# A change to a kernel

A Trainium2 kernel in Tile. Each change is traced through the code before it is run; then its result is given, and at the end why.

## The inputs

From the reference program:

~~~python
D_MODEL = 1024
BATCH = 1
SEQ = 1024
DEPTH = 1
MEM_LEN = 256
N_HEADS_MLA = 8
QK_NOPE_DIM = 64
QK_ROPE_DIM = 32
QK_HEAD_DIM = QK_NOPE_DIM + QK_ROPE_DIM
V_HEAD_DIM = 64
Q_LORA_RANK = 3 * D_MODEL // 8
KV_LORA_RANK = D_MODEL // 4
MLA_WIDTH = N_HEADS_MLA * V_HEAD_DIM
CONV_WIDTH = D_MODEL // 2
CONV_K = 3
N_HEADS_MEM = 4
MEM_HEAD_DIM = 128
MEM_WIDTH = N_HEADS_MEM * MEM_HEAD_DIM
N_BRANCH = 3
ROPE_BASE = 10000.0
Q_BLOCK = 128
EPS = 1e-6
IN_SIZES = (Q_LORA_RANK, KV_LORA_RANK, QK_ROPE_DIM,
            CONV_WIDTH, CONV_WIDTH, CONV_WIDTH,
            MEM_WIDTH,
            MLA_WIDTH, CONV_WIDTH, MEM_WIDTH,
            N_BRANCH * D_MODEL)
IN_WIDTH = sum(IN_SIZES)
kernel_name = 'hybrid_mla_shortconv_memxattn_encoder'
_drawn_inputs = setup_inputs
def setup_inputs(seed: int = 0) -> dict:
    key = jax.random.key(seed)
    ks = jax.random.split(key, 24)
    def nrm(k, shape, scale):
        return jax.random.normal(k, shape, jnp.float32) * scale
    def gain(k, shape):
        return 1.0 + 0.1 * jax.random.normal(k, shape, jnp.float32)
    x = nrm(ks[0], (BATCH, SEQ, D_MODEL), 1.0)
    mem = nrm(ks[1], (BATCH, MEM_LEN, D_MODEL), 1.0)
    offset = jax.random.randint(ks[2], (BATCH, 1), 0, 1024, dtype=jnp.int32)
    positions = jnp.arange(SEQ, dtype=jnp.int32)[None, :] + offset
    return {
        'x': x,
        'mem': mem,
        'positions': positions,
        'norm_g': gain(ks[3], (DEPTH, D_MODEL)),
        'w_in': nrm(ks[4], (DEPTH, D_MODEL, IN_WIDTH), D_MODEL ** -0.5),
        'b_gate': nrm(ks[5], (DEPTH, N_BRANCH * D_MODEL), 0.1),
        'q_norm_g': gain(ks[6], (DEPTH, Q_LORA_RANK)),
        'w_uq': nrm(ks[7], (DEPTH, Q_LORA_RANK, N_HEADS_MLA * QK_HEAD_DIM), Q_LORA_RANK ** -0.5),
        'kv_norm_g': gain(ks[8], (DEPTH, KV_LORA_RANK)),
        'w_ukv': nrm(ks[9], (DEPTH, KV_LORA_RANK, N_HEADS_MLA * (QK_NOPE_DIM + V_HEAD_DIM)), KV_LORA_RANK ** -0.5),
        'q_head_g': gain(ks[10], (DEPTH, QK_HEAD_DIM)),
        'k_head_g': gain(ks[11], (DEPTH, QK_HEAD_DIM)),
        'conv_w': nrm(ks[12], (DEPTH, CONV_K, CONV_WIDTH), CONV_K ** -0.5),
        'conv_b': nrm(ks[13], (DEPTH, CONV_WIDTH), 0.1),
        'mem_norm_g': gain(ks[14], (DEPTH, D_MODEL)),
        'w_mkv': nrm(ks[15], (DEPTH, D_MODEL, 2 * MEM_WIDTH), D_MODEL ** -0.5),
        'mem_q_g': gain(ks[16], (DEPTH, MEM_HEAD_DIM)),
        'mem_k_g': gain(ks[17], (DEPTH, MEM_HEAD_DIM)),
        'w_br_attn': nrm(ks[18], (DEPTH, MLA_WIDTH, D_MODEL), MLA_WIDTH ** -0.5),
        'w_br_conv': nrm(ks[19], (DEPTH, CONV_WIDTH, D_MODEL), CONV_WIDTH ** -0.5),
        'w_br_mem': nrm(ks[20], (DEPTH, MEM_WIDTH, D_MODEL), MEM_WIDTH ** -0.5),
        'w_out': nrm(ks[21], (DEPTH, D_MODEL, D_MODEL), D_MODEL ** -0.5),
    }
def setup_inputs(seed=0):
    import zlib
    import numpy as np
    out = dict(_drawn_inputs(seed))
    spreads = {}
    factors = {'b_gate': 4.716,
     'q_norm_g': 8.0,
     'kv_norm_g': 8.0,
     'q_head_g': 8.0,
     'k_head_g': 8.0,
     'mem_norm_g': 8.0,
     'mem_q_g': 8.0,
     'mem_k_g': 8.0,
     'conv_b': 6.672}
    for name, (base, spread) in spreads.items():
        noise = np.random.default_rng([zlib.crc32(name.encode()), seed]).standard_normal(out[name].shape)
        drawn = base * np.exp(spread * noise) if base else spread * noise
        out[name] = __import__('jax').numpy.asarray(drawn.astype(out[name].dtype))
    for name, factor in factors.items():
        out[name] = (out[name] * factor).astype(out[name].dtype)
    return out
~~~

## The kernel

This version passes the check below. Parts that the changes do not touch are left out, as marked.

~~~python
from contextlib import ExitStack
import numpy as np
import concourse.bass as bass
import concourse.tile as tile
from concourse import mybir
from concourse.masks import make_identity
F32 = mybir.dt.float32
F32R = mybir.dt.float32r
I32 = mybir.dt.int32
U16 = mybir.dt.uint16
AF = mybir.ActivationFunctionType
ALU = mybir.AluOpType
AX = mybir.AxisListType
PSUM = bass.MemoryType.PSUM
P = 128
LATE = (0, 1.5, 1.2)
RB = (1,30,46)
BP, BT, BW, BPP = 1,1,1,2
LQ, LT, LO = 1,1,0
MT = (16,16,16)
MP = (8,8,8)
LO_N = (3,1)
XB = 4
WE = "PPVPVPVP"
PD = [(0,0,0,0,0)]+[(0,0,0,0,0)]*2+[(9,9,9,9,9)]*5
PULLS = [0] * 8 + [60]
S = 1024
D = 1024
TB = S // P
KT = D // P
M = 256
H = 8
DN, DR, DH, DV = 64, 32, 96, 64
QL, KL = 384, 256
HM, DM = 4, 128
EPS = 1e-6
MAGIC = 12582912.0
NB = 256
def _turn_parts():
    from fractions import Fraction
    two_pi = Fraction("6.28318530717958647692528676655900576839433879875021164194988918461563281257241799725606965068")
    rest = 1 / two_pi
    parts = []
    for i in range(5):
        unit = Fraction(1, 2 ** (14 + 12 * i))
        q = rest / unit
        n = q.numerator // q.denominator
        parts.append(float(n * unit))
        rest -= n * unit
    return parts
def _halves(t, x):
    t = t.bitcast(U16)
    if len(t.shape) == 2:
        return t.rearrange("p (c h) -> p h c", h=2)[:, x]
    return t.rearrange("p a (c h) -> p h a c", h=2)[:, x]
def step(gen, n=10 ** 9):
    for _, _ in zip(range(n), gen):
        pass
class K:
    def __init__(self, tc, a):
        self.tc = tc
        self.nc = tc.nc
        self.a = a
    def split(self, raw, hi, lo, eng="P", eng_lo=None):
        nc = self.nc
        eng_lo = eng_lo or eng
        if eng == "P":
            nc.gpsimd.tensor_scalar(out=hi, in0=raw, scalar1=1.0, scalar2=1.0, op0=ALU.mult, op1=ALU.mult)
        elif eng == "A":
            nc.scalar.copy(hi, raw)
        else:
            nc.vector.tensor_copy(hi, raw)
        e = nc.gpsimd if eng_lo == "P" else nc.vector
        e.tensor_tensor(out=lo, in0=raw, in1=hi.bitcast(F32), op=ALU.subtract)
    def planes(self, src, pl, plt):
        n = pl.shape[-1]
        for x in range(2):
            self.nc.vector.tensor_copy(pl[:, x], _halves(src, x))
            self.turned = self.nc.sync.dma_start_transpose(plt[:, x], pl[:, x]).ins
    def words(self, out, plt):
        for x in range(2):
            self.nc.scalar.copy(_halves(out, x), plt[:, x])
    def evac(self, ps, hi, lo, scale=None):
        nc = self.nc
        if scale is None:
            nc.scalar.copy(hi, ps)
            nc.vector.tensor_tensor(out=lo, in0=ps, in1=hi.bitcast(F32), op=ALU.subtract)
        else:
            nc.scalar.activation(out=hi, in_=ps, func=AF.Copy, scale=scale)
            nc.vector.scalar_tensor_tensor(out=lo, in0=ps, scalar=scale, in1=hi.bitcast(F32), op0=ALU.mult, op1=ALU.subtract)
    def rstd(self, out, ssq, n):
        nc = self.nc
        k = ssq.shape[-1]
        nc.vector.tensor_scalar(out=out, in0=ssq, scalar1=1.0 / n, scalar2=EPS, op0=ALU.mult, op1=ALU.add)
        nc.gpsimd.tensor_tensor(out=out, in0=out, in1=self.nhalf[:, :k], op=ALU.pow)
    def mm3(self, out, lh, ll, rh, rl, f, e):
        mm = self.nc.tensor.matmul
        mm(out, lh, rh, start=f, stop=False)
        mm(out, lh, rl, start=False, stop=False)
        mm(out, ll, rh, start=False, stop=e)
    def pool(self, st, name, bufs=1, side="left", **k):
        return st.enter_context(self.tc.tile_pool(name=name, bufs=bufs, side=side, reuse_waits="tile", **k))
    def psum(self, st, name):
        return st.enter_context(self.tc.tile_pool(name=name, bufs=1, space=PSUM, reuse_waits="tile"))
    def run(self):
        tc, nc, a = self.tc, self.nc, self.a
        with ExitStack() as st:
            const = self.pool(st, "const")
            dram = st.enter_context(tc.tile_pool(name="dram", bufs=1, space=bass.MemoryType.DRAM))
            self.const = const
            self.ident = const.tile([P, P], F32, name="ident")
            make_identity(nc, self.ident)
            self.nhalf = const.tile([P, 8], F32, name="nhalf")
            nc.gpsimd.memset(self.nhalf, -0.5)
            nc.scalar.activation(out=const.tile([P, 8], F32, name="warm"), in_=self.nhalf, func=AF.Sin)
            sm = self.small = const.tile([P, 132], F32, name="small")
            self.gc, self.bg = sm[:, 0:8], sm[:, 8:32]
            self.cw = sm[:, 32:48].rearrange("p (c k) -> p c k", k=4)
            self.mg, self.hg = sm[:, 48:50], sm[:DH, 50:52]
            d = self.d = {}
            d["r"] = dram.tile([8, P, 3, S], F32, name="d_r")
            for n in ("ga", "gm"):
                d[n] = dram.tile([P, 4, S], F32, name="d_" + n)
            for n in ("oc", "om", "oa"):
                for x in "hl":
                    d[n + x] = dram.tile([P, 4, S], F32, name="d_%s%s" % (n, x))
            for n in "qk":
                d[n] = dram.tile([H, DH, 2, S], F32, name="d_" + n)
            d["v"] = dram.tile([P, TB, H, 2 * DV], F32, name="d_v")
            self.st = st
            self.s_o = st.enter_context(ExitStack())
            with ExitStack() as s2:
                sh = st.enter_context(ExitStack())
                hp = self.pool(sh, "hT")
                self.hh = hp.tile([P, KT, S], F32R, name="hh")
                self.hl = hp.tile([P, KT, S], F32R, name="hl")
# ... lines 137 to 139 left out
    def rope_tables(self, pool, pos, big, big2):
        nc, a, v = self.nc, self.a, self.nc.vector
        sh = [P, TB, 16]
        self.tabs = pool.tile([P, 2, 2, TB, 2, 16], F32, name="tabs")
        inv = self.small[:, 52:68]
        gr = self.small[:, 68:132].rearrange("p (i d) -> p i d", d=DR)
        gs = pool.tile([P, 2, DR], F32, name="gs")
        v.tensor_scalar_mul(gs[:, :, :16], gr[:, :, 16:], -1.0)
        v.tensor_copy(gs[:, :, 16:], gr[:, :, :16])
        posf = pool.tile([P, TB], F32, name="posf")
# ... lines 150 to 166 left out
        for i, part in enumerate(reversed(_turn_parts())):
# ... lines 168 to 170 left out
            yield
            v.scalar_tensor_tensor(out=f_ if i == 0 else n_, in0=h_, scalar=part, in1=n_, op0=ALU.mult, op1=ALU.subtract)
            yield
            if i:
# ... lines 175 to 195 left out
        sn, cs = hi, lo
        nc.scalar.activation(out=sn, in_=t, func=AF.Sin)
        nc.scalar.activation(out=cs, in_=n, func=AF.Sin)
        for i in range(2):
            for j, (tr, g) in enumerate(((cs, gr), (sn, gs))):
                v.tensor_tensor(out=self.tabs[:, i, j], in0=tr.unsqueeze(2).broadcast_to([P, TB, 2, 16]),
                                in1=g[:, i].rearrange("p (a b) -> p a b", a=2).unsqueeze(1).broadcast_to([P, TB, 2, 16]), op=ALU.mult)
                yield
    def phase1(self, sr):
        tc, nc, a, d = self.tc, self.nc, self.a, self.d
        v, gp = nc.vector, nc.gpsimd
        with ExitStack() as st:
            wk = self.pool(st, "wk0")
            sl = st.enter_context(ExitStack())
            wlp = self.pool(sl, "wlat", side="right")
            xp = self.pool(sl, "xp", side="right")
            s_ps = sl.enter_context(ExitStack())
            ps = self.psum(s_ps, "ps0")
            man = sl.enter_context(ExitStack())
            man.enter_context(tc.manual_schedule(engines={mybir.EngineType.PE}))
            gl = wlp.tile([P, QL + KL], F32, name="gl")
            wh = wlp.tile([P, KT, 672], F32R, name="wh")
            wl = wlp.tile([P, KT, 672], F32R, name="wl")
            X, HN, LT, KN, QN = {}, {}, {}, {}, {}
            def load_x1(tb):
                X[tb] = xp.tile([P, D], F32, name="raw", bufs=XB),
                nc.sync.dma_start(X[tb][0], a["x"][tb * P:(tb + 1) * P, :])
            def load_x2(tb):
                X[tb] += xp.tile([P, KT, P], F32, name="raw", bufs=XB),
                nc.sync.dma_start(X[tb][1], a["xt"][tb])
            def load_x(tb):
                load_x1(tb)
                load_x2(tb)
            def stA1(tb):
                x = X[tb][0]
                st1 = wk.tile([P, 2], F32, name="st1", bufs=3)
                nc.scalar.activation(out=x, in_=x, func=AF.Square, accum_out=st1[:, 0:1])
                self.rstd(st1[:, 1:2], st1[:, 0:1], D)
                rb = ps.tile([P, 4, P], F32, name="tr", bufs=2)[:, 0, :]
                nc.tensor.transpose(rb, st1[:, 1:2].broadcast_to([P, P]), self.ident)
                X[tb] += rb,
            def stA(tb, n=2):
                ts = slice(tb * P, (tb + 1) * P)
                if len(X[tb]) == 2:
                    stA1(tb)
                _, xt, rb = X.pop(tb)
                for g in range(n):
                    ks = range(g * KT // n, (g + 1) * KT // n)
                    c = slice(ks[0], ks[-1] + 1)
                    for kt in ks:
                        v.scalar_tensor_tensor(out=xt[:, kt, :], in0=xt[:, kt, :], scalar=self.gc[:, kt:kt + 1], in1=rb, op0=ALU.mult, op1=ALU.mult)
                    self.split(xt[:, c], self.hh[:, c, ts], self.hl[:, c, ts], "A", "V")
            def stB(*tbs, rb={}):
                acc = {}
                for tb in tbs:
                    t = [ps.tile([P, 512], F32, name=n, bufs=3) for n in ("pq", "pk")]
                    acc[tb] = t[0][:, :QL], t[1][:, :KL + DR]
                seq = [(kt + LATE[i] + 1.6 * (tb != tbs[0]), kt, i, tb) for kt in range(KT) for i in range(3) for tb in tbs]
                seq = [x[1:] for x in (sorted(seq) if len(tbs) > 1 else seq)]
                n = {tb: 0 for tb in tbs}
                for i, (kt, t, tb) in enumerate(seq):
                    if i in rb:
                        rb[i]()
                    ts = slice(tb * P, (tb + 1) * P)
                    lhs = (self.hl if t == 2 else self.hh)[:, kt, ts]
                    w = (wl if t == 1 else wh)[:, kt]
                    n[tb] += 1
                    for o, c in zip(acc[tb], (slice(0, QL), slice(QL, 672))):
                        nc.tensor.matmul(o, lhs, w[:, c], start=n[tb] == 1, stop=n[tb] == 3 * KT)
                for tb in tbs:
                    finB(tb, *acc[tb])
            def finB(tb, pq, pk):
                kro = wk.tile([P, 4, DR], F32, name="kro", bufs=TB)
                kp = kro[:, 0, :]
                nc.scalar.copy(kp, pk[:, KL:])
                s = wk.tile([P, 5], F32, name="st2", bufs=TB)
                ls = wk.tile([P, QL + KL], F32, name="ls", bufs=TB - 1)
                nc.scalar.activation(out=ls[:, :QL], in_=pq, func=AF.Square, scale=QL ** -0.5, accum_out=s[:, 0:1])
                nc.scalar.activation(out=ls[:, QL:], in_=pk[:, :KL], func=AF.Square, scale=KL ** -0.5, accum_out=s[:, 1:2])
                nc.scalar.activation(out=kro[:, 1, :], in_=kp, func=AF.Square, accum_out=s[:, 4:5])
                self.rstd(s[:, 2:4], s[:, 0:2], 1.0)
                v.scalar_tensor_tensor(out=ls[:, :QL], in0=pq, scalar=s[:, 2:3], in1=gl[:, :QL], op0=ALU.mult, op1=ALU.mult)
                v.scalar_tensor_tensor(out=ls[:, QL:], in0=pk[:, :KL], scalar=s[:, 3:4], in1=gl[:, QL:], op0=ALU.mult, op1=ALU.mult)
                HN[tb] = (ls, kro, s[:, 4:5])
            def stC(tb):
                ls = HN[tb][0]
                hi = wk.tile([P, 5, P], F32R, name="lath", bufs=2)
                lo = wk.tile([P, 5, P], F32R, name="latl", bufs=2)
                for c0, n in ((0, 3), (3, 2)):
                    tr = ps.tile([P, 4, P], F32, name="tr", bufs=2)
                    for j in range(n):
                        nc.tensor.transpose(tr[:, j, :], ls[:, (c0 + j) * P:(c0 + j + 1) * P], self.ident)
                    self.evac(tr[:, :n, :], hi[:, c0:c0 + n, :], lo[:, c0:c0 + n, :])
                LT[tb] = (hi, lo)
            def stD(tb):
                hi, lo = LT.pop(tb)
                _, kro, spe = HN.pop(tb)
                kp = kro[:, 0, :]
                tabs = self.tabs
# ... lines 295 to 298 left out
                pv = ps.tile([P, 4, 2, DV], F32, name="mm", bufs=3)
                for k in range(2):
                    self.mm3(pv, hi[:, 3 + k, :], lo[:, 3 + k, :], wkh[:, k, 512:], wkl[:, k, 512:], k == 0, k == 1)
                vst = wd.tile([P, 4, 4, DV], F32R, name="vst")
# ... lines 303 to 305 left out
                pk = ps.tile([P, H, DN], F32, name="mm", bufs=3)
                for k in range(2):
                    self.mm3(pk, hi[:, 3 + k, :], lo[:, 3 + k, :], wkh[:, k, :512], wkl[:, k, :512], k == 0, k == 1)
                kn = KN[tb] = wd.tile([P, H, DH], F32, name="kn")
                sq = wd.tile([P, H, DN], F32, name="sq")
                nc.scalar.activation(out=sq, in_=pk, func=AF.Square)
                s = wd.tile([P, 2 * H], F32, name="kst", bufs=2)
                v.tensor_reduce(out=s[:, :H], in_=sq, axis=AX.X, op=ALU.add)
                v.tensor_scalar_add(s[:, :H], s[:, :H], spe)
                self.rstd(s[:, H:], s[:, :H], DH)
                v.tensor_tensor(out=kn[:, :, :DN], in0=pk, in1=s[:, H:].unsqueeze(2).broadcast_to([P, H, DN]), op=ALU.mult)
                v.tensor_tensor(out=kn[:, :, DN:], in0=kro[:, 3, :].unsqueeze(1).broadcast_to([P, H, DR]),
                                 in1=s[:, H:].unsqueeze(2).broadcast_to([P, H, DR]), op=ALU.mult)
                self.pull(PD[tb][1])
                qn = QN[tb] = wd.tile([P, H, DH], F32, name="qn")
                s = wd.tile([P, 2 * H], F32, name="qst", bufs=2)
                pqs = []
                for g in range(2):
                    pq = ps.tile([P, 4, DH], F32, name="mm", bufs=3)
                    pqs.append(pq)
                    for k in range(3):
                        self.mm3(pq, hi[:, k, :], lo[:, k, :], wqh[:, k, g * 384:(g + 1) * 384], wql[:, k, g * 384:(g + 1) * 384], k == 0, k == 2)
                    hs = slice(4 * g, 4 * g + 4)
                    sq = wd.tile([P, H, DN], F32, name="sq").rearrange("p a b -> p (a b)")[:, :4 * DH].rearrange("p (a b) -> p a b", b=DH)
                    nc.scalar.activation(out=sq, in_=pq, func=AF.Square)
                    rs = slice(H + 4 * g, H + 4 * g + 4)
                    v.tensor_reduce(out=s[:, hs], in_=sq, axis=AX.X, op=ALU.add)
                    self.rstd(s[:, rs], s[:, hs], DH)
                    self.pull(PD[tb][2 + g])
                    v.tensor_tensor(out=qn[:, hs, :], in0=pq, in1=s[:, rs].unsqueeze(2).broadcast_to([P, 4, DH]), op=ALU.mult)
                rb = wd.tile([P, H, DN], F32, name="sq")[:, :, :DR]
                tab = lambda i, j: self.tabs[:, 0, i, tb, j, :].unsqueeze(1).broadcast_to([P, H, 16])
                gp.tensor_tensor(out=rb[:, :, :16], in0=qn[:, :, DN + 16:], in1=tab(1, 0), op=ALU.mult)
                gp.tensor_tensor(out=rb[:, :, 16:], in0=qn[:, :, DN:DN + 16], in1=tab(1, 1), op=ALU.mult)
                gp.tensor_tensor(out=qn[:, :, DN:], in0=qn[:, :, DN:],
                                 in1=self.tabs[:, 0, 0, tb].rearrange("p a b -> p (a b)").unsqueeze(1).broadcast_to([P, H, DR]), op=ALU.mult)
                gp.tensor_tensor(out=qn[:, :, DN:], in0=qn[:, :, DN:], in1=rb, op=ALU.add)
            def stE(tb):
                for N, n in ((KN, "k"), (QN, "q")):
                    src, pl = N[tb], self.pl[n]
                    t = N[tb] = wd.tile([P, 2, H, P], U16, name="plt", bufs=1)
                    for x in range(2):
                        v.tensor_copy(pl[:, x, :, :DH], _halves(src, x))
                        nc.sync.dma_start_transpose(t[:, x], pl[:, x].rearrange("p a b -> p (a b)"))
            def stF(tb):
                ts = slice(tb * P, (tb + 1) * P)
                for src, dst, i in ((KN.pop(tb), d["k"], 1), (QN.pop(tb), d["q"], 0)):
                    for g in range(2):
                        hs = slice(4 * g, 4 * g + 4)
                        w = wd.tile([DH, 4, P], F32, name="pw", bufs=2)
                        for x in range(2):
                            nc.scalar.copy(_halves(w, x), src[:DH, x, hs])
                        t = wd.tile([DH, 4, 2, P], F32R, name="qkt", bufs=2)
                        self.evac(w, t[:, :, 0, :], t[:, :, 1, :], self.hg[:, i:i + 1])
                        for x in range(2):
                            nc.sync.dma_start(dst[4 * g:4 * g + 4, :, x, ts].rearrange("h d s -> d h s"), t[:, :, x, :].bitcast(F32))
            s_stg = st.enter_context(ExitStack())
            stg = self.pool(s_stg, "stg")
            def load_w(kt):
                raw = stg.tile([P, 672], F32, name="sw", bufs=KT)
                nc.sync.dma_start(raw, a["w_lat"][:, kt, :])
                return raw
            warm = ps.tile([P, 4, P], F32, name="tr", bufs=2)
            for i in range(24):
                nc.tensor.transpose(warm[:, i % 4, :], self.ident, self.ident)
            raws = []
            load_x1(0)
            load_x2(0)
            nc.sync.dma_start(self.small, a["small"])
            raws.append(load_w(0))
            load_x1(1)
            raws.append(load_w(1))
            load_x2(1)
            raws.append(load_w(2))
            raws.append(load_w(3))
            raws.append(load_w(4))
            raws.append(load_w(5))
            raws.append(load_w(6))
            raws.append(load_w(7))
            pos = wk.tile([P, TB], I32, name="pos")
            nc.sync.dma_start(pos, a["positions"])
            nc.sync.dma_start(gl, a["lat_g"].partition_broadcast(P))
            load_x(2)
            stA(0, 4)
            for kt in range(KT):
                self.split(raws[kt], wh[:, kt, :], wl[:, kt, :], "A", WE[kt])
            load_x(3)
            stB(0, 1, rb={RB[0]: lambda: stA(1, 4), RB[1]: lambda: stA(2), RB[2]: lambda: stA(3)})
            for t in range(2, TB):
                if t + 2 < TB:
                    load_x(t + 2)
                    stB(t, rb={12: lambda: stA(t + 2)})
                else:
                    stB(t)
                if t == 4:
                    big = xp.tile([P, D], F32, name="raw", bufs=XB)
                    step(self.rope_tables(wk, pos, big[:, :768], big[:, 768:]))
                if t == 2:
                    s_stg.close()
                    wp = self.pool(st, "wu")
                    wkh = wp.tile([P, 2, 1024], F32R, name="wkh")
                    wkl = wp.tile([P, 2, 1024], F32R, name="wkl")
                    wqh = wp.tile([P, 3, 768], F32R, name="wuqh")
                    wql = wp.tile([P, 3, 768], F32R, name="wuql")
                    up = [(a["w_ukv"], wkh, wkl, k) for k in range(2)] + [(a["w_uq"], wqh, wql, k) for k in range(3)]
                if t >= TB - 5 + 0 and up:
                    src, h_, l_, k = up.pop(0)
                    n = src.shape[-1]
                    raw = xp.tile([P, D], F32, name="raw", bufs=XB)
                    nc.sync.dma_start(raw[:, :n], src[:, k])
                    self.split(raw[:, :n], h_[:, k], l_[:, k], "A", "P")
                if t == TB - 2:
                    stC(0)
# ... lines 419 to 426 left out
            self.mm = lambda hf: ps.tile([P, 512], F32, name="fm", bufs=3)
            wd = self.pool(st, "wk1")
            self.pl = {n: wd.tile([P, 2, H, P], U16, name="pl" + n) for n in "kq"}
# ... lines 430 to 442 left out
    def dense(self, items):
        nc = self.nc
        raws, ws = {}, {}
        def load(i):
            if i < len(items) and i not in raws:
                raws[i] = items[i].get("raw") or self.wp.tile([P, 1024], F32, name="wraw", bufs=2)
                nc.sync.dma_start(raws[i], items[i]["src"])
        def split(i):
            if i < len(items):
                dst = items[i].get("dst")
                if dst is None:
                    dst = [self.wp.tile([P, 1024], F32R, name=n, bufs=2) for n in ("whi", "wlo")]
                load(i)
                self.split(raws[i], dst[0], dst[1], *items[i].get("eng", "P"))
                ws[i] = dst
        load(0)
# ... lines 459 to 461 left out
        i = -1
        while i + 1 < len(items):
            i += 1
            split(i + 1)
            load(i + 2)
            wh, wl = ws.pop(i)
            if "body" in items[i]:
                yield from items[i]["body"](wh, wl)
    def feat(self, fin):
        def body(wh, wl):
            mm = self.nc.tensor.matmul
            for hf in range(2):
                c = slice(hf * 512, hf * 512 + 512)
                o = self.mm(hf)
                for k in range(KT):
                    w1, w2 = wh[:, k * P:(k + 1) * P], wl[:, k * P:(k + 1) * P]
                    mm(o, w1, self.hh[:, k, c], start=k == 0, stop=False)
                    yield
                    mm(o, w1, self.hl[:, k, c], start=False, stop=False)
                    yield
                    mm(o, w2, self.hh[:, k, c], start=False, stop=k == KT - 1)
                    if k == KT - 1:
                        fin(hf, c, o)
                    yield
        return body
    def pull(self, n=10 ** 9):
        for _ in range(n):
            try:
                next(self.gen)
            except StopIteration:
                return
            self.pulled += 1
    def pull_to(self, n):
        self.pull(n - self.pulled)
    def conv_items(self, wk):
        nc, a, d, v = self.nc, self.a, self.d, self.nc.vector
        items = []
        for c in range(4):
            T = {}
            def f_c(hf, cs, o, T=T):
                if hf == 0:
                    T["cc"] = wk.tile([P, S], F32, name="cc", bufs=1)
                    T["z"] = wk.tile([P, S + 2], F32, name="z", bufs=1)
                nc.scalar.copy(T["cc"][:, cs], o)
            def f_u(hf, cs, o, T=T, c=c):
                z, cw = T["z"], self.cw
                v.tensor_tensor(out=z[:, 1 + hf * 512:513 + hf * 512], in0=o, in1=T["cc"][:, cs], op=ALU.mult)
                if hf == 1:
                    nc.gpsimd.memset(z[:, 0:1], 0.0)
                    nc.gpsimd.memset(z[:, S + 1:S + 2], 0.0)
                    t = T["t"] = wk.tile([P, S], F32, name="t", bufs=1)
                    v.tensor_scalar(out=t, in0=z[:, 0:S], scalar1=cw[:, c, 0:1], scalar2=cw[:, c, 3:4], op0=ALU.mult, op1=ALU.add)
                    v.scalar_tensor_tensor(out=t, in0=z[:, 1:S + 1], scalar=cw[:, c, 1:2], in1=t, op0=ALU.mult, op1=ALU.add)
                    v.scalar_tensor_tensor(out=t, in0=z[:, 2:S + 2], scalar=cw[:, c, 2:3], in1=t, op0=ALU.mult, op1=ALU.add)
            def f_b(hf, cs, o, T=T):
                v.tensor_tensor(out=T["t"][:, cs], in0=o, in1=T["t"][:, cs], op=ALU.mult)
            def f_g(hf, cs, o, T=T, c=c):
                t = T["t"]
                if hf == 0:
                    T["sg"] = wk.tile([P, S], F32, name="csg", bufs=1)
                sg = T["sg"]
                nc.scalar.activation(out=sg[:, cs], in_=o, func=AF.Sigmoid)
                v.tensor_tensor(out=sg[:, cs], in0=o, in1=sg[:, cs], op=ALU.mult)
                v.tensor_tensor(out=t[:, cs], in0=t[:, cs], in1=sg[:, cs], op=ALU.mult)
                if hf == 1:
                    oh = wk.tile([P, S], F32R, name="coh", bufs=1)
                    ol = wk.tile([P, S], F32R, name="col", bufs=1)
# ... lines 529 to 534 left out
    def gate_items(self, name, base):
        nc, a, d, v = self.nc, self.a, self.d, self.nc.vector
        items = []
        for c in range(4):
            T = {}
            def fin(hf, cs, o, T=T, c=c):
                if hf == 0:
                    T["sg"] = self.wp.tile([P, S], F32, name="sg", bufs=3)
                sg = T["sg"]
                nc.scalar.activation(out=sg[:, cs], in_=o, func=AF.Sigmoid)
                v.tensor_tensor(out=sg[:, cs], in0=o, in1=sg[:, cs], op=ALU.mult)
                if hf == 1:
                    nc.sync.dma_start(d[name][:, c, :], sg)
            items.append(dict(src=a["w_feat"][base + c], body=self.feat(fin)))
        return items
    def r_items(self):
        nc, a, d = self.nc, self.a, self.d
        items = []
        for f in range(8):
            for b in range(3):
                T = {}
                def fin(hf, cs, o, T=T, f=f, b=b):
                    if hf == 0:
                        T["sg"] = self.wp.tile([P, S], F32, name="sg", bufs=3)
                    nc.scalar.activation(out=T["sg"][:, cs], in_=o, func=AF.Identity, bias=self.bg[:, b * 8 + f:b * 8 + f + 1])
                    if hf == 1:
                        nc.sync.dma_start(d["r"][f, :, b, :], T["sg"])
                items.append(dict(src=a["w_feat"][24 + b * 8 + f], body=self.feat(fin)))
        return items
    def phase2(self, st, sh):
        tc, nc, a, d = self.tc, self.nc, self.a, self.d
        v = nc.vector
        with ExitStack() as sm:
            mp = self.pool(sm, "mp", side="right")
            mt = M // P
            self.mk = [mp.tile([P, HM, M], F32R, name="mk" + x) for x in "hl"]
            self.mv = [mp.tile([P, mt, HM * DM], F32R, name="mv" + x) for x in "hl"]
            with ExitStack() as s2:
                self.ps = self.psum(s2, "ps1")
                self.nmm = 3
                self.mm = lambda hf: self.ps.tile([P, 512], F32, name="mm", bufs=self.nmm)
                with ExitStack() as s3:
# ... lines 577 to 582 left out
                    wq_t = [wq.tile([P, KT, 512], F32R, name="wq" + x) for x in "hl"]
# ... lines 584 to 611 left out
    def br_items(self):
# ... lines 613 to 617 left out
        def ahead(n):
            while n > len(sigs) and todo:
                f, b = todo.pop(0)
                t = self.wp.tile([P, S], F32, name="sg", bufs=3)
                nc.sync.dma_start(t, d["r"][f, :, b, :])
                nc.scalar.activation(out=t, in_=t, func=AF.Sigmoid)
                sigs[f, b] = t
        self.ahead = ahead
        items = []
        for g, b, n in order:
            def body(wh, wl, g=g, b=b, n=n):
                mm = nc.tensor.matmul
                rh, rl = self.o[n]
                for x in range(2):
                    f = 2 * g + x
                    ahead(2)
                    sig = sigs.pop((f, b))
                    first, last = [[x[1] for x in order if x[0] == g][j] == b for j in (0, 2)]
                    if first:
                        acc[f] = (self.acc2 if f in (2, 3) else self.accp).tile([P, S], F32, name="acc", bufs=2)
                    for hf in range(2):
                        for l, j in zip(self.lo, LO_N):
                            step(l, j)
                        c = slice(hf * 512, hf * 512 + 512)
                        o = self.mm(hf)
                        for k in range(4):
# ... lines 644 to 649 left out
                            if k == 3:
                                if first:
                                    v.tensor_tensor(out=acc[f][:, c], in0=o, in1=sig[:, c], op=ALU.mult)
                                else:
                                    v.tensor_tensor(out=sig[:, c], in0=o, in1=sig[:, c], op=ALU.mult)
                                    v.tensor_tensor(out=acc[f][:, c], in0=acc[f][:, c], in1=sig[:, c], op=ALU.add)
# ... lines 656 to 660 left out
    def mem_norm(self, wk):
        nc, a, v = self.nc, self.a, self.nc.vector
        gb = wk.tile([P, D], F32, name="mgb")
        nc.sync.dma_start(gb, a["mem_norm_g"].partition_broadcast(P))
        for t_ in range(M // P):
            ts = slice(t_ * P, (t_ + 1) * P)
            x = wk.tile([P, D], F32, name="mx")
            nc.sync.dma_start(x, a["mem"][ts, :])
            xs = wk.tile([P, D], F32, name="mxs")
            s1 = wk.tile([P, 2], F32, name="ms1", bufs=2)
            nc.scalar.activation(out=xs, in_=x, func=AF.Square, accum_out=s1[:, 0:1])
            self.rstd(s1[:, 1:2], s1[:, 0:1], D)
            v.scalar_tensor_tensor(out=xs, in0=x, scalar=s1[:, 1:2], in1=gb, op0=ALU.mult, op1=ALU.mult)
            self.pull(24)
            for g in range(2):
                tr = self.ps.tile([P, 4, P], F32, name="tr1", bufs=1)
                for j in range(4):
                    kt = 4 * g + j
                    nc.tensor.transpose(tr[:, j, :], xs[:, kt * P:(kt + 1) * P], self.ident)
                self.evac(tr, self.mh[:, 4 * g:4 * g + 4, ts], self.ml[:, 4 * g:4 * g + 4, ts])
                self.pull(12)
    def mkv_items(self, wk):
        nc, a = self.nc, self.a
        self.mh = wk.tile([P, KT, M], F32R, name="mh")
        self.ml = wk.tile([P, KT, M], F32R, name="ml")
        self.pm = [self.ps.tile([P, 2, 512], F32, name="pm", bufs=2) for _ in range(M // P)]
        items = []
        for kt in range(KT):
            def body(wh, wl, kt=kt):
                f, e = kt == 0, kt == KT - 1
                for t_ in range(M // P):
                    ts = slice(t_ * P, (t_ + 1) * P)
                    for lhs, w, s_, e_ in ((self.mh, wh, f, False), (self.mh, wl, False, False), (self.ml, wh, False, e)):
                        for hf in range(2):
                            nc.tensor.matmul(self.pm[t_][:, hf, :], lhs[:, kt, ts], w[:, hf * 512:hf * 512 + 512], start=s_, stop=e_)
                            yield
            items.append(dict(src=a["w_mkv"][:, kt, :], body=body))
        return items
    def mem_kv_a(self, wk):
        self.mkn = []
        for t_ in range(M // P):
            self.evac(self.pm[t_][:, 1, :], self.mv[0][:, t_, :], self.mv[1][:, t_, :])
            kn = wk.tile([P, HM, DM], F32, name="mkn", bufs=2)
            self.head_norm(wk, kn, self.pm[t_][:, 0, :].rearrange("p (h d) -> p h d", d=DM), HM, DM)
            self.mkn.append(kn)
    def mem_kv_b(self, wk):
        nc = self.nc
        for t_ in range(M // P):
            ts = slice(t_ * P, (t_ + 1) * P)
            tr = self.ps.tile([P, 4, P], F32, name="tr1", bufs=1)
            for h in range(HM):
                nc.tensor.transpose(tr[:, h, :], self.mkn[t_][:, h, :], self.ident)
            self.evac(tr, self.mk[0][:, :, ts], self.mk[1][:, :, ts], self.mg[:, 1:2])
            self.pull(12)
    def head_norm(self, wk, out, ps, nh, dh):
        nc = self.nc
        sq = wk.tile([P, nh, dh], F32, name="hsq", bufs=1)
        nc.scalar.activation(out=sq, in_=ps, func=AF.Square)
        s = wk.tile([P, 2 * nh], F32, name="hst", bufs=3)
        nc.vector.tensor_reduce(out=s[:, :nh], in_=sq, axis=AX.X, op=ALU.add)
        self.rstd(s[:, nh:], s[:, :nh], dh)
        nc.vector.tensor_tensor(out=out, in0=ps, in1=s[:, nh:].unsqueeze(2).broadcast_to([P, nh, dh]), op=ALU.mult)
    def mem_attn(self, st, wq, swq):
        tc, nc, a, d = self.tc, self.nc, self.a, self.d
        v, ps = nc.vector, self.ps
# ... lines 726 to 728 left out
        QN, QT, PR, PT = {}, {}, {}, {}
        def q(tb):
            ts = slice(tb * P, (tb + 1) * P)
            pq = ps.tile([P, 512], F32, name="mm", bufs=3)
            for kt in range(KT):
                self.mm3(pq, self.hh[:, kt, ts], self.hl[:, kt, ts], wq[0][:, kt, :], wq[1][:, kt, :], kt == 0, kt == KT - 1)
            QN[tb] = wk.tile([P, HM, DM], F32, name="qn", bufs=1)
            self.head_norm(wk, QN[tb], pq.rearrange("p (h d) -> p h d", d=DM), HM, DM)
            QN[tb] = turn(QN[tb].rearrange("p h d -> p (h d)"), 512)
        def turn(x, n):
            pl = wk.tile([P, 2, n], U16, name="pl%d" % n, bufs=BP)
            plt = wk.tile([P, 2, n // P, P], U16, name="plt%d" % n, bufs=BT)
            self.planes(x, pl, plt)
            return plt
        def back(plt, n):
            w = wk.tile([P, n // P, P], F32, name="pw", bufs=BW) if n == S else wk.tile([P, S // P, P], F32, name="pw", bufs=BW)[:, :n // P]
            self.words(w, plt)
            return w
        def qt(tb):
            QT[tb] = (wk.tile([P, HM, P], F32R, name="qh"), wk.tile([P, HM, P], F32R, name="ql"))
            self.evac(back(QN.pop(tb), 512), *QT[tb], self.mg[:, 0:1])
        def sm(tb):
            qh, ql = QT.pop(tb)
            s = ps.tile([P, HM, M], F32, name="s")
            for h in range(HM):
                self.mm3(s[:, h, :], qh[:, h, :], ql[:, h, :], self.mk[0][:, h, :], self.mk[1][:, h, :], True, True)
            mx = wk.tile([P, 4 * HM], F32, name="mx4", bufs=3)
            v.tensor_reduce(out=mx[:, 0:HM], in_=s, axis=AX.X, op=ALU.max)
            v.tensor_scalar_mul(mx[:, HM:2 * HM], mx[:, 0:HM], -sc)
            p = wk.tile([P, HM, M], F32, name="p", bufs=BPP)
            for h in range(HM):
                nc.scalar.activation(out=p[:, h, :], in_=s[:, h, :], func=AF.Exp, scale=sc, bias=mx[:, HM + h:HM + h + 1], accum_out=mx[:, 2 * HM + h:2 * HM + h + 1])
            v.reciprocal(mx[:, 3 * HM:], mx[:, 2 * HM:3 * HM])
            nc.gpsimd.tensor_tensor(out=p, in0=p, in1=mx[:, 3 * HM:].unsqueeze(2).broadcast_to([P, HM, M]), op=ALU.mult)
            PR[tb] = turn(p.rearrange("p h m -> p (h m)"), S)
        def t(tb):
            blk, j = divmod(tb, NB // P)
            js = slice(j * P, (j + 1) * P)
            w = back(PR.pop(tb), S)
            if j == 0:
                PT[blk] = [[wk.tile([P, 2, mt, NB], F32R, name="pt" + x) for x in "hl"] for _ in range(2)]
            for g in range(2):
                self.evac(w[:, 4 * g:4 * g + 4].rearrange("p (h k) c -> p h k c", h=2), PT[blk][g][0][:, :, :, js], PT[blk][g][1][:, :, :, js])
        def o(blk):
            bs = slice(blk * NB, (blk + 1) * NB)
            pts = PT.pop(blk)
            for g in range(2):
                gs = slice(2 * g, 2 * g + 2)
                gm = wk.tile([P, 2, NB], F32, name="gm", bufs=1)
                nc.sync.dma_start(gm, d["gm"][:, gs, bs])
                po = ps.tile([P, 2, NB], F32, name="po")
# ... lines 780 to 785 left out
                oh = wk.tile([P, 2, NB], F32R, name="omh", bufs=1)
                ol = wk.tile([P, 2, NB], F32R, name="oml", bufs=1)
# ... lines 788 to 791 left out
        for i in range(TB + 2):
# ... lines 793 to 799 left out
            if i == TB:
                with tc.issue_after(self.turned):
                    self.load_q(0)
                    self.load_head(0)
                    self.load_q(1)
            self.pull((MP if i < TB else MT)[0])
            if 0 <= i - LQ < TB:
                sm(i - LQ)
            self.pull((MP if i < TB else MT)[1])
            if 0 <= i - LQ - LT < TB:
                t(i - LQ - LT)
            self.pull((MP if i < TB else MT)[2])
            b = i - LQ - LT - LO - 1
            if b >= 0 and b % 2 == 0 and b // 2 < TB // 2:
                o(b // 2)
    def open_heads(self):
        self.HD = {}
        self.s_kvq = self.st.enter_context(ExitStack())
        self.kvq = self.pool(self.s_kvq, "kvq", bufs=2)
        self.QB = {}
    def load_head(self, h):
        if h >= H:
            return
        nc, d, kp = self.nc, self.d, self.kvq
        k = kp.tile([DH, 2, S], F32R, name="k")
        vv = kp.tile([P, TB, 2 * DV], F32R, name="v")
        nc.sync.dma_start(k.bitcast(F32), d["k"][h])
        nc.sync.dma_start(vv.bitcast(F32), d["v"][:, :, h, :])
        self.HD[h] = (k, vv)
    def load_q(self, u):
        h, c = divmod(u, S // NB)
        if h < H:
            q = self.QB[u] = self.kvq.tile([DH, 2, NB], F32R, name="q", bufs=3)
            self.nc.sync.dma_start(q.bitcast(F32), self.d["q"][h][:, :, c * NB:(c + 1) * NB])
    def mla(self, st, sh):
        tc, nc, a, d = self.tc, self.nc, self.a, self.d
        v, ps = nc.vector, self.ps
        sc = DH ** -0.5
        nj = NB // P
        NBLK = S // NB
# ... lines 840 to 845 left out
        def sm(i):
# ... lines 847 to 850 left out
            q = self.QB[i // nj]
            ts = slice(i % nj * P, (i % nj + 1) * P)
            s = ps.tile([P, S], F32, name="s", bufs=2)
            for qi, ki, s_, e_ in ((0, 0, True, False), (0, 1, False, False), (1, 0, False, True)):
                for hf in range(2):
                    c = slice(hf * 512, hf * 512 + 512)
                    nc.tensor.matmul(s[:, c], q[:, qi, ts], k[:, ki, c], start=s_, stop=e_)
            mx = wk.tile([P, 4], F32, name="mx", bufs=4)
            v.reduce_max(out=mx[:, 0:1], in_=s, axis=AX.X)
            v.tensor_scalar_mul(mx[:, 1:2], mx[:, 0:1], -sc)
            p = wk.tile([P, S], F32, name="p", bufs=2)
            nc.scalar.activation(out=p, in_=s, func=AF.Exp, scale=sc, bias=mx[:, 1:2], accum_out=mx[:, 2:3])
            v.reciprocal(mx[:, 3:4], mx[:, 2:3])
            nc.gpsimd.tensor_scalar(out=p, in0=p, scalar1=mx[:, 3:4], scalar2=1.0, op0=ALU.mult, op1=ALU.mult)
            pl = wk.tile([P, 2, S], U16, name="pl", bufs=2)
            PL[i] = wk.tile([P, 2, TB, P], U16, name="plt", bufs=3)
# ... lines 867 to 869 left out
        def t(i):
            u, j = divmod(i, nj)
            js = slice(j * P, (j + 1) * P)
            if j == 0:
                PT[u] = [wk.tile([P, TB, NB], F32R, name="pt" + x) for x in "hl"]
            pl = PL.pop(i).rearrange("p h a b -> p h (a b)")
            p = wk.tile([P, TB, P], F32, name="pw", bufs=2)
            pw = halves(p.rearrange("p a b -> p (a b)"))
            nc.scalar.copy(pw[:, 0], pl[:, 0])
            nc.scalar.copy(pw[:, 1], pl[:, 1])
            self.split(p, PT[u][0][:, :, js], PT[u][1][:, :, js], "P", "V")
        def pv(u):
            h, blk = divmod(u, NBLK)
            bs = slice(blk * NB, (blk + 1) * NB)
            vv = HD[h][1]
            pth, ptl = PT.pop(u)
            po = ps.tile([P, NB], F32, name="po")
            for kb in range(TB):
                nc.tensor.matmul(po, vv[:, kb, :], pth[:, kb, :], start=kb == 0, stop=False)
            for kb in range(TB):
                nc.tensor.matmul(po, vv[:, kb, :], ptl[:, kb, :], start=False, stop=kb == TB - 1)
            pr, od = divmod(h, 2)
            if od == 0 and blk == 0:
                cur["o"] = wk.tile([P, S], F32, name="o", bufs=1)
            o = cur["o"]
            a0, b0 = (0, 64) if od == 0 else (64, 0)
            tmp = wk.tile([P, NB], F32, name="otmp")
            nc.scalar.copy(tmp[a0:a0 + 64, :], po[b0:b0 + 64, :])
            v.tensor_tensor(out=o[a0:a0 + 64, bs], in0=po[a0:a0 + 64, :], in1=tmp[a0:a0 + 64, :], op=ALU.add)
            if od == 1:
                gp = nc.gpsimd
                oh = wk.tile([P, NB], F32R, name="oah")
                ol = wk.tile([P, NB], F32R, name="oal")
                ga = wk.tile([P, NB], F32, name="ga")
# ... lines 904 to 908 left out
        N = H * TB
        r_end = 1248 + 24 * 48
        rest = 72
        for i in range(N + 7):
# ... lines 913 to 923 left out
            if 0 <= i - 3 < N:
                t(i - 3)
            self.pull(n - n // 2 if i < N else n)
        wk_s.close()
        self.alloc_o(self.pool(self.st, "oc", side="right"), "oc")
# ... lines 929 to 934 left out
    def alloc_o(self, pool, n):
        self.o[n] = [pool.tile([P, 4, S], F32R, name=n + x) for x in "hl"]
    def load_o(self, n):
        for k in range(4):
            for t, x in zip(self.o[n], "hl"):
                self.tc.keep_in_program_order(self.nc.sync.dma_start(t[:, k, :].bitcast(F32), self.d[n + x][:, k, :]))
                yield
    def open_out(self):
        self.accp = self.pool(self.st, "acc")
        self.alloc_o(self.pool(self.s_o, "om"), "om")
        self.lo = [self.load_o("om")]
    def phase3(self, st):
# ... lines 947 to 949 left out
        with ExitStack() as s2:
            yp = self.pool(st, "y", side="right")
            self.y = [[yp.tile([P, S], F32R, name="y%d%s" % (f, x)) for x in "hl"] for f in range(6)]
# ... lines 953 to 961 left out
            self.y += [[yp.tile([P, S], F32R, name="y%d%s" % (f, x)) for x in "hl"] for f in (6, 7)]
# ... lines 963 to 966 left out
        for f in range(8):
            raw = wp.tile([P, S], F32, name="wraw", bufs=2)
            nc.sync.dma_start(raw, a["w_out"][:, f, :])
            hi, lo = (wo_p.tile([P, D], F32R, name="wo%d%s" % (f, x)) for x in "hl")
            self.split(raw, hi, lo, *("AV" if f % 2 else "PP"))
            wo.append((hi, lo))
        def load_xr(tb):
            x = self.accp.tile([P, D], F32, name="acc", bufs=2) if tb % 4 < 2 else wp.tile([P, D], F32, name="sg", bufs=3)
            nc.sync.dma_start(x, a["x"][tb * P:(tb + 1) * P, :])
            return x
        def fin(tb, c, po, x):
            v.tensor_tensor(out=x[:, c], in0=po, in1=x[:, c], op=ALU.add)
            nc.sync.dma_start(a["out"][tb * P:(tb + 1) * P, c], x[:, c])
        def mm(po, f, tb, c):
            ts = slice(tb * P, (tb + 1) * P)
            self.mm3(po, self.y[f][0][:, ts], self.y[f][1][:, ts], wo[f][0][:, c], wo[f][1][:, c], f == 0, f == 7)
        half = [slice(0, 512), slice(512, 1024)]
        xs = [load_xr(tb) for tb in range(4)]
        po = [[ps.tile([P, 512], F32, name="mm", bufs=8) for _ in half] for _ in range(4)]
# ... lines 986 to 991 left out
        for tb in range(4, TB):
            x = load_xr(tb)
            n = 512 if tb < TB - 1 else 256
            for c0 in range(0, D, n):
                c = slice(c0, c0 + n)
                o = ps.tile([P, 512], F32, name="mm", bufs=8)[:, :n]
# ... lines 998 to 1000 left out
_SHAPES = {
# ... lines 1002 to 1035 left out
def kernel(**inputs):
# ... lines 1037 to 1040 left out
    for name, arr in layout(inputs).items():
        assert arr.shape == _SHAPES[name]
        arrays["in_" + name] = arr
        aps[name] = nc.dram_tensor("in_" + name, arr.shape, mybir.dt.from_np(arr.dtype), kind="ExternalInput").ap()
    out = nc.dram_tensor("out_0_dram", (1, S, D), F32, kind="ExternalOutput").ap()
# ... lines 1046 to 1051 left out
~~~

## The check

Each version is built for the chip and then run in the instruction-level simulator with its race detector on. The run must end, and the outputs must be finite and agree with the reference within bounds. A version can fail by a data race, a semaphore race, a deadlock, NaN or inf, wrong values, a read of memory that it has not written, or a refusal by the build. The simulator fills memory that was never written with NaN and refuses most reads of bytes that still belong to an earlier tile. Tile gives a tile its slot at its first write; tiles of one tag take their slots in the order in which the code first writes them, while other ready work may be reordered; a deadlock over slots is found when the kernel is built.

## Change 1, to the kernel above

~~~diff
--- before.py
+++ after.py
@@ -112,6 +112,8 @@
             make_identity(nc, self.ident)
             self.nhalf = const.tile([P, 8], F32, name="nhalf")
             nc.gpsimd.memset(self.nhalf, -0.5)
+            self.ones = const.tile([P, 1], F32, name="ones")
+            nc.gpsimd.memset(self.ones, 1.0)
             nc.scalar.activation(out=const.tile([P, 8], F32, name="warm"), in_=self.nhalf, func=AF.Sin)
             sm = self.small = const.tile([P, 132], F32, name="small")
             self.gc, self.bg = sm[:, 0:8], sm[:, 8:32]
@@ -221,24 +223,34 @@
                 X[tb] = xp.tile([P, D], F32, name="raw", bufs=XB),
                 nc.sync.dma_start(X[tb][0], a["x"][tb * P:(tb + 1) * P, :])
             def load_x2(tb):
-                X[tb] += xp.tile([P, KT, P], F32, name="raw", bufs=XB),
-                nc.sync.dma_start(X[tb][1], a["xt"][tb])
+                X[tb] = X.get(tb, ()) + (xp.tile([P, KT, P], F32, name="raw", bufs=XB),)
+                nc.sync.dma_start(X[tb][-1], a["xt"][tb])
             def load_x(tb):
                 load_x1(tb)
                 load_x2(tb)
             def stA1(tb):
                 x = X[tb][0]
+                tr = ps.tile([P, 4, P], F32, name="tr", bufs=2)
                 st1 = wk.tile([P, 2], F32, name="st1", bufs=3)
-                nc.scalar.activation(out=x, in_=x, func=AF.Square, accum_out=st1[:, 0:1])
-                self.rstd(st1[:, 1:2], st1[:, 0:1], D)
-                rb = ps.tile([P, 4, P], F32, name="tr", bufs=2)[:, 0, :]
+                ssq = st1[:, 0:1]
+                if len(X[tb]) > 1:
+                    nc.scalar.activation(out=x, in_=x, func=AF.Square, accum_out=ssq)
+                else:
+                    sq = stg.tile([P, KT, P], F32, name="sq")
+                    ssq = tr[:, 1, 0:1]
+                    for g in range(2):
+                        c = slice(4 * g, 4 * g + 4)
+                        nc.scalar.activation(out=sq[:, c], in_=x[:, c], func=AF.Square)
+                        for kt in range(4 * g, 4 * g + 4):
+                            nc.tensor.matmul(ssq, sq[:, kt, :], self.ones, start=kt == 0, stop=kt == KT - 1)
+                self.rstd(st1[:, 1:2], ssq, D)
+                rb = tr[:, 0, :]
                 nc.tensor.transpose(rb, st1[:, 1:2].broadcast_to([P, P]), self.ident)
-                X[tb] += rb,
+                X[tb] = X[tb][-1], rb
             def stA(tb, n=2):
                 ts = slice(tb * P, (tb + 1) * P)
-                if len(X[tb]) == 2:
-                    stA1(tb)
-                _, xt, rb = X.pop(tb)
+                stA1(tb)
+                xt, rb = X.pop(tb)
                 for g in range(n):
                     ks = range(g * KT // n, (g + 1) * KT // n)
                     c = slice(ks[0], ks[-1] + 1)
@@ -373,7 +385,6 @@
             load_x2(0)
             nc.sync.dma_start(self.small, a["small"])
             raws.append(load_w(0))
-            load_x1(1)
             raws.append(load_w(1))
             load_x2(1)
             raws.append(load_w(2))
~~~

### Trace

1. The diff, hunk by hunk.
 - `run`: new `ones` [128, 1] F32 in `const`, memset by gpsimd.
 - `load_x2`: builds the tuple with `X.get(tb, ())`, and the DMA targets `X[tb][-1]`. Tag `raw`, 4 slots.
 - `stA1`: the `tr` tile (tag `tr`, 2 banks) is named earlier. With a one-entry tuple, squares of `xt` go to `sq` (pool `stg`, 4096 bytes) and eight matmuls sum them into `tr[:, 1, 0:1]`. `X[tb]` becomes `(xt, rb)`.
 - `stA`: always calls `stA1` and unpacks two entries.
 - Load list: `load_x1(1)` removed.

2. Which blocks take the new branch?
 - tb 0 runs `load_x1(0)` then `load_x2(0)`: two entries. tb 2 to 7 use `load_x`: two entries.
 - tb 1 runs only `load_x2(1)`: `X.get(1, ())` gives `()`, so `X[1] = (xt,)`.
 - At tb 2, `X[tb][0]` is x and `X[tb][-1]` is xt. After `X[tb] = X[tb][-1], rb`, the `xt, rb = X.pop(tb)` matches. For tb 1, `[0]` and `[-1]` are both xt, as intended.
 - `stg` is a closure name assigned at `stg = self.pool(s_stg, "stg")`, before `stA(0, 4)`. The only use in `stA1`, at tb 1, comes inside `stB(0, 1, ...)`, and `s_stg.close()` comes at t == 2, after it.

3. Does the sum have the right axis and value?
 - `stA` multiplies `xt[:, kt, :]` by the per-partition `gc[:, kt:kt+1]` and by `rb`. `rb` is the transpose of `st1[:, 1:2].broadcast_to([P, P])`, so token j's factor stands in column j.
 - Thus xt has features on partitions and tokens on the free axis. `layout` is left out, so that `xt` is an unscaled transpose of x rests on this use of it.
 - By the Trainium skill's TensorE page a matmul gives `lhsT.T @ rhs`. With lhsT = `sq[:, kt, :]` [128 features, 128 tokens] and rhs = `ones` [128, 1], the output is [128 tokens, 1], one feature tile's sum. kt 0, 3 and 7 carry start, neither and stop; all 1024 features are counted once. `rstd` divides by n = D = 1024, so the value agrees with the ACT path's `accum_out`.

4. Operands.
 - Both matmul operands are F32 in SBUF and the output is one fp32 column of a PSUM bank. No F32R operand appears.
 - `rstd` reads `ssq` from PSUM on VectorE, its only tensor input, and writes `st1[:, 1:2]` in SBUF. `k = ssq.shape[-1]` is 1. The gpsimd `pow` then touches only `st1` and `nhalf`, never PSUM.

5. Can the shared bank lose the sum, or be read unwritten?
 - `tr` is [P, 4, P] F32 = 2048 bytes, one bank. Column 128 holds `ssq`; columns 0 to 127 hold `rb`.
 - The PSUM page of the Trainium skill says a start matmul clears the written bits of the whole bank, not the data. The kt 0 matmul does that before any accumulation; kt 1 to 7 then add to column 128.
 - The transpose into `rb` also clears bits, but its input is `st1[:, 1:2]`, which follows the VectorE read of `ssq` through `rstd`. The group is over and read by then. PE and VectorE are thus not in that bank together.
 - The open `pq`/`pk` groups of tb 0 stand in other banks, so clearing this one does not reach them.
 - For tb 1, `st1[:, 0:1]` is never written. Its readers: `rstd` takes `ssq` from PSUM, and the transpose takes column 1 only. No unwritten read.

6. Is xt damaged, or `sq` read early?
 - The ACT path squares x in place; the new path writes `sq[:, c]` for c = 0:4 and 4:8, leaving xt whole. The later VectorE scaling overwrites xt after the ACT read, a tracked WAR.
 - Matmuls kt 0 to 3 read the first half, 4 to 7 the second; each half is written just above. `ones` is written in `run` under that name before `phase1`.

7. PE order is manual. Does the earlier program point make a cycle?
 - The sort keys for `stB(0, 1)` run 0, 1.0, 1.2, 1.5, 1.6: tb 1 first appears at i = 4. `stA(1, 4)` is called at i = RB[0] = 1, so `hh` of tb 1 is written before PE reads it.
 - At i = 1 PE waits for the ACT squares, which need only the xt1 DMA and the `sq` slot, then for `rstd` on VectorE and gpsimd. None needs a later PE instruction. The weight splits need only DMAs.
 - `tr` slots by first write: warm 0, tb 0 slot 1, tb 1 slot 0, tb 2 slot 1, tb 3 slot 0. Warm has no reader, and each later reuse waits for VectorE reads of an earlier block. No cycle.

8. `raw` rotation with one tile fewer.
 - Order: x0, xt0, xt1, x2 fill four slots. xt2 waits for x0, freed by the square of tb 0. x3 waits for a slot from `stA(0)`, and xt3 for xt1 or x2, freed by `stA(1)` or `stA(2)`.
 - Everything those need (small, `w_lat` pieces, xt1, xt2) is issued before x3 in code. From t = 2 each `load_x(t + 2)` needs slots of blocks already consumed or being consumed. No DMA waits on a later one.

9. Space.
 - `stg` grows from 8 × 2688 = 21504 to 25600 bytes. After its close, `wu` takes 2 × 8192 + 2 × 9216 = 34816 bytes with `wk0`, `wlat`, `xp` and hT still open. The enlarged `stg` is smaller than what replaces it, so it sets no new peak. `ones` adds a padded 32 bytes.
 - Reuse of `sq` bytes by `wu` comes after the eight matmuls and carries a tile wait.

10. Weighing. No fault was found in indexing, axes, bits, order, slots or space. The riskiest new access is `ssq` sharing a bank with `rb`; it is closed by `self.rstd(st1[:, 1:2], ssq, D)` standing between the sum and the transpose that depends on its result. What remains is the unseen `layout` and an F32 matmul with one moving column. The forecast is a pass.

Verdict before the run: it passes the check (chance of passing: 88 in 100).

### Result

The version passed the check.

## Why change 1 passed

A near version deadlocked:

~~~text
DeadlockException: Deadlock detected!
Tile raw_204 (needed by I-205, InstDMACopy from kernel.py::227) is waiting for a slot of tag 'raw' (without tag= or offset=, a tile's tag is its name) of pool 'xp' (bufs=4); all of that tag's slots are held by raw_143, raw_160, raw_162, raw_202.
If the tiles on a line above must be live at the same time, raise bufs= for their tag or give some of them another tag.
  line 1058, in kernel: with tile.TileContext(nc, schedule_with_timeline_sim=True) as tc:
~~~

From that version to this one:

~~~diff
--- before.py
+++ after.py
@@ -237,5 +237,5 @@
                     nc.scalar.activation(out=x, in_=x, func=AF.Square, accum_out=ssq)
                 else:
-                    sq = xp.tile([P, KT, P], F32, name="raw", bufs=XB)
+                    sq = stg.tile([P, KT, P], F32, name="sq")
                     ssq = tr[:, 1, 0:1]
                     for g in range(2):
~~~

The easiest place to break was the `raw` tag with its four slots. In code order its first writes run x0, xt0, xt1, x2, xt2, x3, xt3. xt2 takes the slot of x0 and x3 takes that of xt0, so xt3 finds xt1, x2, xt2 and x3 in the slots. It needs `stA(1)` to finish with xt1, or the square of block 2 to finish with x2.

The line that allows this is `sq = stg.tile([P, KT, P], F32, name="sq")`: the squares of block 1 need no `raw` slot.

The near version wrote `sq` as a `raw` tile, inside `stA(1, 4)`, after `load_x(3)` in code. Tiles of one tag are first written in code order, so `sq` stood behind xt3. xt1 could not be released without `sq`. x2 was likely held too: the square of block 2 writes its `st1`, whose first write comes after that of block 1's `st1`, which needs the sum over `sq`. xt2 waits on the same square, and x3 on the square of block 3, whose `st1` is first written after those of blocks 1 and 2.

The message fits: raw_204, a DMA, waits while raw_143, raw_160, raw_162 and raw_202 hold every slot; they are likely xt3 and xt1, x2, xt2, x3. That build gave no program. The rule on first writes comes from the stated check, the cycle from the code and message.

The trace in hindsight. Step 8 decided it, with step 7: xt3 needs xt1 or x2 freed, and block 1's squares wait only on the xt1 DMA and the `sq` slot, which lies in `stg`. Step 8 did not say that a scratch tile in tag `raw` would close a cycle there. The recount agrees: block 1's first matmul in the `stB` sequence at i = 4, `stg` from 21504 to 25600 bytes, `wu` 34816 bytes. Step 3 rested on the left-out `layout`; the pass settles that doubt for the simulator, and the F32 matmul with one moving column as well. A run on a chip is not run.

To carry over. When a change adds a scratch tile to a block that frees slots of a rotating tag, list that tag's first writes in code order: if the scratch tile shares the tag and stands behind a load that waits for this block's release, and that release cannot come without the scratch tile, the slots deadlock.
